# A change to a kernel

A Trainium2 kernel in raw Bass. Each change is traced through the code before it is run; then its result is given, and at the end why.

## The inputs

From the reference program:

~~~python
D_MODEL = 1024
BATCH = 1
SEQ = 512
DEPTH = 1
MEM_LEN = 256
MIX_WIDTH = D_MODEL
GDN_HEADS = 4
GDN_HEAD_DIM = 128
GDN_WIDTH = GDN_HEADS * GDN_HEAD_DIM
CFM_WIDTH = MIX_WIDTH - GDN_WIDTH
GDN_SHORT_CONV = 4
CHUNK = 64
CFM_KERNEL = 31
XATTN_HEADS = 4
XATTN_HEAD_DIM = D_MODEL // XATTN_HEADS
D_FF = 2816
FFN_CONV = 3
EPS = 1e-6
IN_COLS = 4 * GDN_WIDTH + 2 * GDN_HEADS + 2 * CFM_WIDTH
DEPTH_2 = 2
N_A_LAYERS = DEPTH_2 // 2
N_B_LAYERS = DEPTH_2 - N_A_LAYERS
RET_HEADS = 4
RET_QK_DIM = 256
RET_V_DIM = 512
RET_WIDTH = RET_HEADS * RET_V_DIM
RET_QK_WIDTH = RET_HEADS * RET_QK_DIM
RET_CHUNK = 128
ROPE_BASE = 10000.0
SB_HEADS = 8
SB_QK_DIM = 128
SB_V_DIM = 256
SB_QK_WIDTH = SB_HEADS * SB_QK_DIM
SB_WIDTH = SB_HEADS * SB_V_DIM
SB_BLOCK = 128
_drawn_inputs = setup_inputs
def setup_inputs(seed=0):
    out = dict(first_inputs(seed))
    for name, value in second_inputs(seed + 1).items():
        if name != "x":
            out[name + "_2"] = value
    return out
def setup_inputs(seed=0):
    import zlib
    import numpy as np
    out = dict(_drawn_inputs(seed))
    spreads = {}
    factors = {'cfm_ln_b': 3.114,
     'ffn_conv_b': 2.749,
     'ret_norm_post_2': 5.823,
     'kv_norm_2': 6.609,
     'sb_norm_pre_2': 6.175,
     'sb_norm_post_2': 6.991}
    for name, (base, spread) in spreads.items():
        noise = np.random.default_rng([zlib.crc32(name.encode()), seed]).standard_normal(out[name].shape)
        drawn = base * np.exp(spread * noise) if base else spread * noise
        out[name] = __import__('jax').numpy.asarray(drawn.astype(out[name].dtype))
    for name, factor in factors.items():
        out[name] = (out[name] * factor).astype(out[name].dtype)
    return out
~~~

## The kernel

This version passes the check below. Parts that the changes do not touch are left out, as marked.

~~~python
from contextlib import ExitStack
import numpy as np
import concourse.bass as bass
from concourse import mybir
F32 = mybir.dt.float32
F32R = mybir.dt.float32r
ALU = mybir.AluOpType
ACT = mybir.ActivationFunctionType
AXX = mybir.AxisListType.X
T = 512
NB = 4
EPS = 1e-6
# ... lines 13 to 25 left out
class Sig:
    def __init__(self, sem, step=1):
        self.sem, self.step, self.n, self.value, self.dry = sem, step, 0, {}, True
    def __call__(self, key):
        self.n += self.step
        assert self.value.get(key, self.n) == self.n and (self.dry != (key in self.value)), (self.sem.name, key)
        self.value[key] = self.n
        return self.sem, self.step
    def __getitem__(self, key):
        return self.sem, (self.value.get(key, 1) if self.dry else self.value[key])
class Lane:
    def __init__(self, e):
        self.e, self.had = e, {}
    def wait_ge(self, sem, value):
        if self.had.get(sem.name, 0) < value:
            self.had[sem.name] = value
            self.e.wait_ge(sem, value)
# ... lines 43 to 45 left out
    def wait_ge(self, *a, **k):
        return self
# ... lines 48 to 52 left out
class Halves:
    def __init__(self, first, last):
        self.both = first, last
# ... lines 56 to 80 left out
def qkv_tile(n):
    return (4, 8, 0)[n % 6 // 2] + 2 * (n // 6) + n % 2
def weight_order():
    o = []
    for p in range(2):
        o += [("wqkv", qkv_tile(6 * p + i)) for i in range(6)]
# ... lines 87 to 112 left out
def program(nc, A, out):
    root = ExitStack()
    with root:
        def sem(n):
            return root.enter_context(nc.semaphore(n))
# ... lines 118 to 140 left out
        SQ = [alloc(root, f"sq{i}", [128, T]) for i in range(2)]
# ... lines 142 to 147 left out
        KQ = KM[:].rearrange("p (a b) m -> p a (b m)", b=2)
        VM = QK0[:].rearrange("p a t -> p (a t)").rearrange("p (b c) -> p b c", b=2)
        with ExitStack() as ph:
# ... lines 151 to 160 left out
            CA = [alloc(ph, f"ca{i}", [128, T]) for i in range(2)]
# ... lines 162 to 180 left out
        with ExitStack() as ph:
            UP = [alloc(ph, f"up{i}", [128, T + 4]) for i in range(4)]
            UC = [alloc(ph, f"uc{i}", [128, T]) for i in range(4)]
        with ExitStack() as ph:
            CS = alloc(ph, "cs", [128, 2, T])
# ... lines 186 to 258 left out
        d_prm, d_prs, d_cst, d_wab, d_mem, d_cm, d_ch, d_cs, d_dd, d_sb = (
            sig("d_" + n, 16) for n in ("prm", "prs", "cst", "wab", "mem", "cm", "ch", "cs", "dd", "sb"))
# ... lines 261 to 266 left out
        sq, sa, cs, ms, pw, dg, rw, rb, hs = (
            sig(n) for n in ("squares", "square_sums", "col_sums", "mean_sq", "rstd", "diag", "row_bcast", "rb_copy", "h_sums"))
        zero, hvp, yr = sig("zeroed"), sig("h_pool"), sig("y_rstd")
        cv, cva = sig("conv_tap"), sig("conv_act")
# ... lines 271 to 273 left out
        gmm, gdv, gac, ggp = (sig(n) for n in ("gdn_ps", "gdn_vec", "gdn_act", "gdn_pool"))
# ... lines 275 to 285 left out
        signals = [d_prm, d_prs, xsum, d_cst, d_wab, d_mem, d_cm, d_ch, d_cs, d_dd, d_sb, *d_x, *d_h, *d_w, hi, lo, used, xh, xl,
                   x2h, x2l, sq, sa, cs, ms, pw, dg, rw, rb, hs, zero, hvp, yr, cv, cva, wabh, wabl, lgt, lgp, dcv, dca, vtp, vts,
# ... lines 288 to 297 left out
        gpb = {}
# ... lines 299 to 335 left out
        def tensor_program(e):
# ... lines 337 to 351 left out
            def beat():
                bg.tick()
                fg.tick()
                side.tick()
# ... lines 356 to 422 left out
            def h_sum(b, k, hf, first):
# ... lines 424 to 435 left out
                t.then_inc(*cs(("h", b, k, hf)))
# ... lines 437 to 457 left out
            one(PS[7][:], ONE[:], xsq(0), True, True).then_inc(*cs("x"))
# ... lines 459 to 506 left out
            def chain(p):
# ... lines 508 to 512 left out
                for h in range(2):
# ... lines 514 to 517 left out
                    if h:
                        t.then_inc(*gmm((p, "cs", 1)))
# ... lines 520 to 546 left out
                for n_ in range(5):
# ... lines 548 to 556 left out
                    if n_ in (1, 2):
# ... lines 558 to 560 left out
                        for tb in range(NB):
                            t = one(b[:, tb:tb + 1], SQ[h][:, tb * 128:tb * 128 + 128], ONE[:, 0:1], tb == 0, True)
                        t.then_inc(*gmm((p, "cs", 0, h)))
# ... lines 564 to 655 left out
            def mem():
                b = bank(3)
                for k in range(8):
# ... lines 659 to 663 left out
                    t.then_inc(*cs(("m", k)))
# ... lines 665 to 698 left out
            def cfm_norm():
# ... lines 700 to 714 left out
                for c in range(4):
                    pe.wait_ge(*lnq[c])
                    for tb in range(NB):
                        t = one(b[:, tb:tb + 1], SQ[c % 2][:, tb * 128:tb * 128 + 128], ONE[:, 0:1],
# ... lines 719 to 727 left out
            def gdn_out(p):
                yield
                b = bank(4)
                for h in range(2):
                    pe.wait_ge(*onq[(p, h)])
                    for tb in range(NB):
                        t = one(b[:, 4 * h + tb:4 * h + tb + 1], SQ[h][:, tb * 128:tb * 128 + 128], ONE[:, 0:1],
                                h == 0 and tb == 0, True)
                t.then_inc(*onp((p, "cs")))
# ... lines 737 to 761 left out
            def y_sums(b, hf):
# ... lines 763 to 766 left out
                for k in range(apart, 8):
                    pe.wait_ge(*sq[("y", b, k, hf)])
                    t = one(t7, ONE[:], half(SQ, k % 4), False, k == 7)
                t.then_inc(*cs(("y", b, hf)))
# ... lines 771 to 1079 left out
        def scalar_program(e):
# ... lines 1081 to 1083 left out
            def beat(n=1):
                for _ in range(n):
                    bg.tick()
                    fg.tick()
                    side.tick()
                    gp.tick()
# ... lines 1090 to 1101 left out
            def y_square(b, k, src, *after):
# ... lines 1103 to 1106 left out
                square(("y", b, k), SQ[(k - 1) % 2][:] if k else SA[:], src, *after)
            def y_half_square(b, k, hf, src, *after):
                if hf:
                    ac.wait_ge(*(sa[("y", b, k)] if k < 7 and b < 5 else cs[("y", b, 0)]))
                else:
                    ac.wait_ge(*sa[("y", b, 3 if k < 6 else 2)])
                square(("y", b, k, hf), half(SQ, k % 4), src, *after)
            def y_rstd(b, hf):
                ac.wait_ge(*zero["eps"])
                ac.wait_ge(*cs[("y", b, hf)])
                if b > 1:
                    ac.wait_ge(*yv[("y", b - 1, "n", 7, 1)])
                e.activation(YR[:, TH[hf]], PS[7][:, TH[hf]], ACT.Ln, scale=1.0 / 1024, bias=EPB[:]).then_inc(
                    *yr((b, hf, "ln")))
                ac.wait_ge(*yr[(b, hf, "ln")])
                e.activation(YR[:, TH[hf]], YR[:, TH[hf]], ACT.Exp, scale=-0.5).then_inc(*yr((b, hf)))
            def h_square(b, k, hf):
                if hf:
                    ac.wait_ge(*(sa if k in H_PAIR[b] else cs)[("h", b, k, 0)])
                ac.wait_ge(*hv[(b, k, hf)])
                square(("h", b, k, hf), hsq(k), H[:, k, TH[hf]])
            def tile_hi(b, k, hf, g, dst, s, key, free):
                ac.wait_ge(*hv[(b, k, hf)])
                ac.wait_ge(*free)
                e.activation(dst[:, k, TH[hf]], H[:, k, TH[hf]], ACT.Copy, scale=prm(g[0], g[1] + k)).then_inc(
                    *s((key, k, hf)))
            ac.wait_ge(*d_prm["prm"])
            e.preload_act_table_set("natural_log_exp_and_others")
            for k in range(8):
                ac.wait_ge(*d_x[k][k])
                e.activation(XH[:, k, :], xt(k), ACT.Copy, scale=prm("norm_g", k)).then_inc(*xh(("x", k)))
                for n in {0: (1,), 1: (2,), 3: (3,), 7: (4,)}.get(k, ()):
                    ahead(n)
                square(("x", k), xsq(k), xt(k))
            ac.wait_ge(*d_wab["wab"])
            e.activation(WABH[:], WAB, ACT.Copy).then_inc(*wabh(0))
            ac.wait_ge(*zero["eps"])
            ac.wait_ge(*cs["x"])
            e.activation(RB[:], PS[7][:], ACT.Ln, scale=1.0 / 1024, bias=EPB[:]).then_inc(*yr(("x", "ln")))
            ac.wait_ge(*yr[("x", "ln")])
            e.activation(RB[:], RB[:], ACT.Exp, scale=-0.5).then_inc(*yr("x"))
            ac.wait_ge(*d_prs["prs"])
            def conv_act(n):
                p, tile = n // 6, qkv_tile(n)
                dst = hd(R2[p], n % 2) if tile >= 8 else QKS[p][:, (2 if tile >= 4 else 0) + n % 2, :]
                ac.wait_ge(*cv[(n, 3)])
                if p == 0:
                    ac.wait_ge(*xl[("x", 7)])
                e.activation(dst, CA[n % 2][:], ACT.Silu).then_inc(*cva(tile))
            def decay():
                yield
                yield
                ac.wait_ge(*dcv["cum"])
                e.activation(sv(5), sv(3), ACT.Exp).then_inc(*dca("eg"))
                ac.wait_ge(*dcv["rest"])
                e.activation(sv(7), sv(7), ACT.Exp).then_inc(*dca("ekd"))
                yield
                yield
                for p in range(2):
                    for h in range(2):
                        if p and h == 0:
                            relu_exp(0)
                        ac.wait_ge(*dcv[("diff", p, h)])
                        e.activation(hd(R4[p], h), PS[6 + h][:], ACT.Exp).then_inc(*dca(("ea", p, h)))
                        yield
                relu_exp(1)
                for _ in range(2):
                    yield
            def relu_exp(p):
                ac.wait_ge(*dcv[("diff", p, 1)])
                e.activation(UA[p], UA[p], ACT.Relu, scale=-1.0).then_inc(*dca(("relu", p)))
                ac.wait_ge(*dca[("relu", p)])
                e.activation(UA[p], UA[p], ACT.Exp, scale=-1.0).then_inc(*dca(("dec", p)))
            def chain(p):
                QK = QKS[p]
                def squared(n, dst):
                    ac.wait_ge(*cva[(n // 2) * 4 + 2 * p + n % 2])
                    e.activation(dst, QK[:, n, :], ACT.Square).then_inc(*gac((p, "sq", n)))
                for _ in range(0 if p else 2):
                    yield
                for h in range(2):
                    squared(2 + h, hd(R3[p], h))
                for _ in range(6):
                    yield
                ac.wait_ge(*gmm[(p, "tl")])
                e.activation(UT[p], PS[KBANK[p][0]][:], ACT.Copy).then_inc(*gac((p, "tl", 0)))
                yield
                for n_ in range(5):
                    if n_ < 2:
                        if p:
                            ac.wait_ge(*gmm[(0, "cs", 0, n_)])
                        squared(n_, SQ[n_][:])
                    yield
                    if n_ < 4:
                        ac.wait_ge(*gmm[(p, "tx", n_)])
                        e.activation(UT[p], PS[KBANK[p][0]][:], ACT.Copy).then_inc(*gac((p, "tl", n_ + 1)))
                    yield
                yield
                for h in range(2):
                    ac.wait_ge(*gmm[(p, "u", h)])
                    e.activation(hd(R3[p], h), PS[KBANK[p][h]][:], ACT.Copy).then_inc(*gac((p, "u", h)))
                yield
                for par in range(2):
                    ac.wait_ge(*gmm[(p, "w", par)])
                    dst = R1[p].rearrange("p (g q c) -> p g q c", q=2, c=64)[:, :, par, :]
                    e.activation(dst, g3(PS[KBANK[p][par]][:]), ACT.Copy).then_inc(*gac((p, "w", par)))
                yield
                for _ in range(16):
                    yield
                for h in range(2):
                    ac.wait_ge(*gmm[(p, "o", 7)])
                    e.activation(QK[:, h, :], PS[6 + h][:], ACT.Copy).then_inc(*gac((p, "ot", h)))
            def mem():
                for k in range(8):
                    ac.wait_ge(*d_mem["mem"])
                    e.activation(MXH[:, k, :], mt(k), ACT.Copy, scale=prm("mem_g", k)).then_inc(*memh(("m", k)))
                    if k >= 2:
                        ac.wait_ge(*cs[("m", k - 2)])
                    e.activation(MSQR[k % 2], mt(k), ACT.Square).then_inc(*memq(k))
                    yield
                for _ in range(3):
                    yield
            tmps = [KQ[:, 2, :], KQ[:, 3, :]]
            def taps_gp(c):
                for j in range(31):
                    w = prm("cw", c * 31 + j)
                    src = CP[:, c, 2 + j:2 + j + T]
                    ac.wait_ge(*glv[(c, "glu")])
                    if j == 0:
                        e.activation(ACC[:, c, :], src, ACT.Identity, scale=w, bias=prm("cb", c)).then_inc(*tpa((c, 0)))
                    else:
                        if j >= 3:
                            ac.wait_ge(*tpp[(c, j - 2)])
                        elif c == ON_GP[1]:
                            ac.wait_ge(*tpp[(ON_GP[0], 28 + j)])
                        if "switch" in gpb:
                            ac.wait_ge(*cva[11])
                        gpb[("tmp", c, j)], gpb["last"] = tmps[j % 2], (c, j)
                        e.activation(tmps[j % 2], src, ACT.Copy, scale=w).then_inc(*tpa((c, j)))
                    yield
            gpb.pop("switch", 0)
            ahead(7)
            ahead(8)
            for n in range(3):
                conv_act(n)
            ac.wait_ge(*dcv["ab1"])
            e.activation(sv3(2), ab[:, :, 4:8], ACT.Sigmoid).then_inc(*dca("beta"))
            e.preload_act_table_set("natural_log_exp_and_others")
            e.activation(LNC[:, 12:16], PRM[:, PCOL["alog"]:PCOL["alog"] + 4], ACT.Exp).then_inc(*dca("ea"))
            e.activation(sv3(0), ab[:, :, 0:4], ACT.Abs).then_inc(*dca("abs"))
            ac.wait_ge(*dca["abs"])
            e.activation(sv(0), sv(0), ACT.Exp, scale=-1.0).then_inc(*dca("exp"))
            ac.wait_ge(*dca["exp"])
            e.activation(sv(0), sv(0), ACT.Ln, bias=1.0).then_inc(*dca("ln"))
            conv_act(3)
            ahead(9)
            side.add(decay())
            beat(3)
            ahead(10)
# ... lines 1266 to 1292 stand in the diff
                beat(2)
                ahead(25 + m)
            def cfm_norm():
                yield
                yield
                for c in range(4):
                    ac.wait_ge(*lnv[("xc", c)])
                    ac.wait_ge(*(lnp[("var", c - 2)] if c >= 2 else onp[(0, "cs")]))
                    e.activation(SQ[c % 2][:], ACC[:, c, :], ACT.Square).then_inc(*lnq(c))
                yield
                yield
            def cfm_tail(c):
                ac.wait_ge(*lnv[("sc", c)])
                e.activation(ACC[:, c, :], ACC[:, c, :], ACT.Silu, bias=prm("lb", c)).then_inc(*lna(c))
                ac.wait_ge(*lna[c])
                ac.wait_ge(*used[39])
                e.activation(X2H[:, 4 + c, :], ACC[:, c, :], ACT.Copy).then_inc(*x2h(("2mix", 4 + c)))
            def gdn_out(p):
                ac.wait_ge(*(lnp[("var", 3)] if p else gmm[(1, "cs", 0, 1)]))
                for h in range(2):
                    ac.wait_ge(*gac[(p, "ot", h)])
                    e.activation(SQ[h][:], QKS[p][:, h, :], ACT.Square).then_inc(*onq((p, h)))
                for _ in range(5):
                    yield
            def head_hi(k):
                ac.wait_ge(*onv[(k // 2, "fin", k % 2)])
                e.activation(X2H[:, k, :], GT[:, k, :], ACT.Copy).then_inc(*x2h(("2mix", k)))
            def mem_v(cg, j):
                for tb in range(2):
                    ac.wait_ge(*used[j + 3 if tb else (j + 3, 0)])
                    ac.wait_ge(*onv[(0, "fin", 1)])
                    ac.wait_ge(*pw["mem"])
                    e.activation(VM[:, tb, cg * 512:cg * 512 + 512], PS[2 * cg + tb][:],
                                 ACT.Copy, scale=LNC[:, 2 + tb:3 + tb]).then_inc(*vma((cg, tb)))
            for c in range(4):
                beat(3)
                ahead(33 + c)
                ac.wait_ge(*gtv[c])
                e.activation(GT[:, c, :], GT[:, c, :], ACT.Silu).then_inc(*gta(c))
                if c == 1:
                    bg.drain()
                    side.drain()
                    side.add(gdn_out(0))
            gp.drain()
            side.add(cfm_norm())
            for g in range(4):
                beat(2)
                ahead(min(37 + g, 39))
            mem_v(0, 32)
            ahead(40)
            head_hi(0)
            head_hi(1)
            fg.drain()
            side.add(gdn_out(1))
            for g in range(4):
                beat(2)
                ahead(min(41 + g, 43))
            mem_v(1, 36)
            ahead(44)
            side.drain()
            for k in WOUT_K:
                if k >= 4:
                    cfm_tail(k - 4)
                if k in (2, 3):
                    head_hi(k)
                beat()
            def y_first(y, b, m, j, bk, src_used=None):
                ac.wait_ge(*used[j])
                if b:
                    y_square(b, m, PS[bk][:])
                e.activation(Y[:, m, :], PS[bk][:], ACT.Copy).then_inc(*ya((y, m)))
            def y_half(b, m, hf, j, mt=1):
                if b < 3:
                    src = PS[y_bank(m, hf)][:, 0:256]
                    ac.wait_ge(*used[fin(j, m, hf, mt)])
                    y_half_square(b, m, hf, src)
                    e.activation(Y[:, m, TH[hf]], src, ACT.Copy).then_inc(*ya((f"y{b}", m, hf)))
                else:
                    s, key = y_done(b, m, hf)
# ... lines 1372 to 1649 left out
                    sout(p - 1)
                    flow["hold"] = False
                    j += 4
                for part in ("gv" if p == 3 else "vg"):
                    for i in range(4):
                        beat(2)
                        ahead(j + i + (4 if p == 3 and part == "v" and i == 3 else 5))
                        if part == "g":
                            ac.wait_ge(*stv[("g", p, i)])
                            e.activation(GS[:, i, :], GS[:, i, :], ACT.Silu).then_inc(*sta(("g", p, i)))
                            flow["g"].add((p, i))
                    if part == "v":
                        if p == 3:
                            for tb in (1, 3):
                                ac.wait_ge(*used[j + 3 if tb == 3 else (j + 3, tb)])
                                ac.wait_ge(*stm[("o", p - 1, 1, 1)])
                                e.activation(VS[:, tb, :], PS[SVB[p][tb]][:], ACT.Copy,
                                             scale=RC[:, tb:tb + 1]).then_inc(*sta(("v", p, tb)))
                            ahead(j + 8)
                        flow["v"].add(p)
                    j += 4
            while len(bg.todo) > 1:
                bg.tick()
            sout(3)
            boundary(5, j, 0, [], 2)
        def vector_program(e):
            ve = Lane(e)
            bg, fg, side, tp = Side(), Side(), Side(), Side()
            st = {"lo": 0}
            def beat(n=1, taps=1):
                for _ in range(n):
                    bg.tick()
                    fg.tick()
                    side.tick()
                    tp.ticks(taps)
            def low(n):
                while st["lo"] < min(n, NS):
                    j = st["lo"]
                    ve.wait_ge(*hi[j])
                    e.tensor_tensor(SL[j % NSPL][:], RAW[j % NRAW][:], SH[j % NSPL][:].bitcast(F32),
                                    ALU.subtract).then_inc(*lo(j))
                    st["lo"] += 1
            def diag(dst, n, col):
                return e.tensor_tensor(dst.rearrange("p (a b) -> p a b", b=128), bm(IDN[:], n), bc(col, 128), ALU.mult)
            def mean_sq(key, n=NB):
                ve.wait_ge(*cs[(*key, h_heads(key[1])[-1], 1)])
                e.tensor_scalar(MSQ[:, 0:n], PS[4][:, 0:n], 1.0 / 1024, EPS, ALU.mult, ALU.add).then_inc(*ms(key))
            def rstd_diag(key):
                ve.wait_ge(*pw[key])
                diag(DG[:], NB, RC[:, 0:NB]).then_inc(*dg(key))
            def row_copy(key):
                ve.wait_ge(*rw[key])
                e.tensor_copy(RB[:], PS[HRB[key[1]]][:]).then_inc(*rb(key))
            ve.wait_ge(*d_prm["prm"])
            for k in range(8):
                ve.wait_ge(*xh[("x", k)])
                e.scalar_tensor_tensor(XL[:, k, :], xt(k), prm("norm_g", k), XH[:, k, :].bitcast(F32), ALU.mult,
                                       ALU.subtract).then_inc(*xl(("x", k)))
                if k:
                    ve.wait_ge(*sq[("x", k)])
                    if k > 1:
                        ve.wait_ge(*xsum[k - 1])
                    e.tensor_tensor(xsq(0), xsq(0), xsq(k), ALU.add).then_inc(*xsum(k))
                for n in {0: (1,), 1: (2,), 3: (3,), 7: (4,)}.get(k, ()):
                    low(n)
            ve.wait_ge(*wabh[0])
            e.tensor_tensor(WABL[:], WAB, WABH[:].bitcast(F32), ALU.subtract).then_inc(*wabl(0))
            ve.wait_ge(*d_cst["one"])
            ve.wait_ge(*d_prs["prs"])
            def conv(n, j, bk):
                tile = qkv_tile(n)
                C = CA[n % 2]
                ve.wait_ge(*used[j])
                ve.wait_ge(*yr["x"])
                ve.wait_ge(*(cv[(n - 1, 3)] if n else zero["pad"]))
                e.tensor_tensor(PAD[:, 4:4 + T], PS[bk][:], RB[:], ALU.mult).then_inc(*cv((n, 0)))
                ve.wait_ge(*cv[(n, 0)])
                if n >= 2:
# ... lines 1728 to 1734 stand in the diff
            def decay():
                yield
                yield
                ve.wait_ge(*gmm["cum"])
                e.tensor_copy(SMV[:, 80:112], PS[6][:, 0:32]).then_inc(*dcv("cum"))
                ve.wait_ge(*dcv["cum"])
                e.tensor_tensor(sv(7), sv(4), sv(3), ALU.subtract).then_inc(*dcv("rest"))
                yield
                ve.wait_ge(*gmm["g16"])
                e.tensor_copy(G16, PS[6][0:16, 0:128]).then_inc(*dcv("g16"))
                yield
                for p in range(2):
                    for h in range(2):
                        ve.wait_ge(*gmm[("grow", p, h)])
                        b = PS[6 + h]
                        for par in range(2):
                            R = RR[par]
                            t = e.tensor_tensor(g3(UA[p][R, h * 256:h * 256 + 256]),
                                                b[R, :].rearrange("p (b q c) -> p b q c", q=2, c=64)[:, :, par, :],
                                                bc(sv3(3)[:, :, 2 * p + h][R], 64), ALU.subtract)
                            if par:
                                t.then_inc(*dcv(("diff", p, h)))
                        yield
                for _ in range(2):
                    yield
            def chain(p):
                QK = QKS[p]
                A_, B_ = (PS[i] for i in KBANK[p])
                for _ in range(2 if p else 4):
                    yield
                ve.wait_ge(*gmm[(p, "cs", 1)])
                e.tensor_scalar(smp(p, MSQK), A_[:, 0:8], 1.0, EPS, ALU.mult, ALU.add).then_inc(*gdv((p, "msk")))
                yield
                ve.wait_ge(*ggp[(p, "rk")])
                e.tensor_tensor(smp(p, FJ), smp(p, RQK), smp(p, RQK), ALU.mult).then_inc(*gdv((p, "rk2")))
                ve.wait_ge(*gdv[(p, "rk2")])
                ve.wait_ge(*dca["beta"])
                e.tensor_tensor(hb(smp(p, FJ)), hb(smp(p, FJ)), by_head(2, p), ALU.mult).then_inc(*gdv((p, "fj")))
                ve.wait_ge(*gdv[(p, "fj")])
                ve.wait_ge(*dca["ekd"])
                e.tensor_tensor(hb(smp(p, FK)), hb(smp(p, FJ)), by_head(7, p), ALU.mult).then_inc(*gdv((p, "fk")))
                yield
                for h in range(2):
                    ve.wait_ge(*vtp[(p, h)])
                    ve.wait_ge(*ggp[(p, "nk")])
                    e.tensor_tensor(h3(R1[p], h), A_[:].rearrange("p (b c) -> p b c", c=128),
                                    bc(smp(p, NK)[:, 4 * h:4 * h + 4], 128), ALU.mult).then_inc(*vts((p, h)))
                    if h == 0:
                        yield
                ve.wait_ge(*gmm[(p, "kk")])
                ve.wait_ge(*ggp[(p, "ul")])
                e.tensor_tensor(UL[p], UL[p], B_[:], ALU.mult).then_inc(*gdv((p, "lt")))
                ve.wait_ge(*d_ch["ch"])
                ve.wait_ge(*gdv[(p, "lt")])
                e.scalar_tensor_tensor(g3(UTT[p]), g3(UL[p]), -1.0, bm(csh["m1t"], 8), ALU.mult, ALU.mult).then_inc(
                    *gdv((p, "tta")))
                ve.wait_ge(*gdv[(p, "tta")])
                e.tensor_tensor(g3(UTT[p]), g3(UTT[p]), bm(csh["id64"], 8), ALU.add).then_inc(*gdv((p, "tt", 0)))
                yield
                yield
                for n_ in range(5):
                    ve.wait_ge(*gmm[(p, "lt", n_)])
                    e.scalar_tensor_tensor(g3(UX[p]), g3(A_[:]), -1.0, bm(csh["id64"], 8), ALU.mult, ALU.add).then_inc(
                        *gdv((p, "xx", n_)))
                    if n_ in (1, 2):
                        h = n_ - 1
                        ve.wait_ge(*gmm[(p, "cs", 0, h)])
                        e.tensor_scalar(smp(p, MSQK + 1)[:, 4 * h:4 * h + 4], B_[:, 0:4], 1.0, EPS, ALU.mult,
                                        ALU.add).then_inc(*gdv((p, "msq", h)))
                    if n_ == 3:
                        ve.wait_ge(*gmm[(p, "qk")])
                        e.tensor_tensor(UA[p], UA[p], B_[:], ALU.mult).then_inc(*gdv((p, "at")))
                    if n_ == 4:
                        ve.wait_ge(*ggp[(p, "rq")])
                        e.tensor_tensor(smp(p, C2), smp(p, RQK + 1), smp(p, RQK + 1), ALU.mult).then_inc(
                            *gdv((p, "c2")))
                    if n_ >= 3:
                        h = n_ - 3
                        ve.wait_ge(*gmm[(p, "qk")])
                        ve.wait_ge(*dca[("ea", p, h)])
                        e.tensor_tensor(QK[:, h, :], QK[:, h, :], hd(R4[p], h), ALU.mult).then_inc(*gdv((p, "qe", h)))
                        e.tensor_copy(EG[p][:, h, :], hd(R4[p], h)[:, 63:T:64]).then_inc(*gdv((p, "eg", h)))
                    yield
                    ve.wait_ge(*gmm[(p, "tx" if n_ < 4 else "tt", n_)])
                    e.tensor_copy(UTT[p], B_[:]).then_inc(*gdv((p, "tt", n_ + 1)))
                    yield
                for h in range(2):
                    ve.wait_ge(*gmm[(p, "keys", h)])
                    ve.wait_ge(*gdv[(p, "fk")])
                    ve.wait_ge(*gdv[(p, "eg", 1)])
                    ve.wait_ge(*dca["eg"])
                    b3 = (A_, B_)[h][:].rearrange("p (b c) -> p b c", c=128)
                    e.tensor_tensor(h3(R2[p], h), b3, bc(sv3(5)[:, :, 2 * p + h], 128), ALU.mult)
                    e.tensor_tensor(h3(R4[p], h), b3, bc(smp(p, FK)[:, 4 * h:4 * h + 4], 128), ALU.mult).then_inc(
                        *gdv((p, "keys", h)))
                yield
                yield
                yield
                VN = QK[:, 2:4, :].rearrange("p h (b c) -> p h b c", c=128)
                U4 = v4(R3[p])
                for n in range(8):
                    tb, R = n // 2, RR[n % 2]
                    ve.wait_ge(*gac[(p, "u", 1)])
                    ve.wait_ge(*gmm[(p, "ws", n)])
                    e.tensor_tensor(VN[R, :, tb, :], U4[R, :, tb, :],
                                    A_[R, 0:256].rearrange("p (h c) -> p h c", h=2), ALU.subtract).then_inc(
                        *gdv((p, "vn", n)))
                    yield
                    if n < 7:
                        ve.wait_ge(*gmm[(p, "kv", n)])
                        ve.wait_ge(*(gdv[(p, "s", n - 1)] if n else ggp[(p, "s0")]))
                        for h in range(2):
                            t = e.scalar_tensor_tensor(SS[:, h, :], SS[:, h, :], EG[p][:, h, n:n + 1],
                                                       B_[:, h * 128:h * 128 + 128], ALU.mult, ALU.add)
                            if h:
                                t.then_inc(*gdv((p, "s", n)))
                    yield
            def mem():
                for k in range(8):
                    ve.wait_ge(*memh[("m", k)])
                    e.scalar_tensor_tensor(MXL[:, k, :], mt(k), prm("mem_g", k), MXH[:, k, :].bitcast(F32), ALU.mult,
                                           ALU.subtract).then_inc(*meml(("m", k)))
                    yield
                ve.wait_ge(*cs[("m", 7)])
                e.tensor_scalar(LNC[:, 0:2], PS[3][:, 0:2], 1.0 / 1024, EPS, ALU.mult, ALU.add).then_inc(*ms("mem"))
                yield
                ve.wait_ge(*pw["mem"])
                diag(DG[:, 0:256], 2, LNC[:, 2:4]).then_inc(*dg("mem"))
                yield
                ve.wait_ge(*rw["mem"])
                ve.wait_ge(*dcv["cum"])
                e.tensor_copy(MRB, PS[3][:, 0:256]).then_inc(*rb("mem"))
                yield
            def taps(c):
                for q in range(31):
                    w = prm("cw", c * 31 + q)
                    src = CP[:, c, 2 + q:2 + q + T]
                    if q == 0:
                        ve.wait_ge(*glv[(c, "glu")])
                        ve.wait_ge(*zero["cp"])
                        ve.wait_ge(*xl[("x", 7)])
                        e.tensor_scalar(ACC[:, c, :], src, w, prm("cb", c), ALU.mult, ALU.add).then_inc(*tpd((c, q)))
                    else:
                        ve.wait_ge(*tpd[(c, q - 1)])
                        e.scalar_tensor_tensor(ACC[:, c, :], src, w, ACC[:, c, :], ALU.mult, ALU.add).then_inc(
# ... lines 1880 to 1891 stand in the diff
            ve.wait_ge(*dcv["ab"])
# ... lines 1893 to 1898 stand in the diff
            ve.wait_ge(*dcv["soft"])
            ve.wait_ge(*dca["ea"])
            e.scalar_tensor_tensor(sv3(1), sv3(1), -1.0, bm(LNC[:, 12:16], 4), ALU.mult, ALU.mult).then_inc(*dcv("g"))
            low(8)
            side.add(decay())
# ... lines 1904 to 1922 stand in the diff
                    ve.wait_ge(*cs[("m", 7)])
                e.tensor_tensor(cp, PS[GLB[c][1]][:], RB[:], ALU.mult).then_inc(*glv((c, "cp")))
                ve.wait_ge(*glv[(c, "cp")])
                ve.wait_ge(*gla[c])
                e.tensor_tensor(cp, cp, VF[:], ALU.mult).then_inc(*glv((c, "glu")))
                low(j + 5)
                if c not in ON_GP:
                    tp.add(taps(c))
# ... lines 1931 to 1937 stand in the diff
                    fg.add(chain(1))
            glu(2, 16)
            glu(3, 18)
            for m in range(8):
                beat(2, 2)
                ve.wait_ge(*used[20 + m])
                ve.wait_ge(*rb["mem"])
                if m == 0:
                    ve.wait_ge(*gmm[(0, "w", 1)])
                if m >= 4:
                    ve.wait_ge(*tpp[gpb["switch"]])
                e.tensor_tensor(KM[:, m, :], PS[m % 2][:, 0:256], MRB, ALU.mult).then_inc(*kmv(m))
                low(24 + m)
            def cfm_norm():
                ve.wait_ge(*lnp["mean"])
                e.tensor_scalar(LNC[:, 4:8], PS[5][:, 0:NB], 1.0 / 512, None, ALU.mult).then_inc(*lnv("mean"))
                ve.wait_ge(*lnv["mean"])
                diag(DG[:], NB, LNC[:, 4:8]).then_inc(*lnv("mdiag"))
                yield
                for c in range(4):
                    ve.wait_ge(*lnp["mrow"])
                    e.tensor_tensor(ACC[:, c, :], ACC[:, c, :], PS[5][:], ALU.subtract).then_inc(*lnv(("xc", c)))
                yield
                ve.wait_ge(*lnp[("var", 3)])
                e.tensor_scalar(LNC[:, 4:8], PS[5][:, 0:NB], 1.0 / 512, EPS, ALU.mult, ALU.add).then_inc(*lnv("var"))
                ve.wait_ge(*pw["ln"])
                diag(DG[:], NB, LNC[:, 8:12]).then_inc(*lnv("vdiag"))
                yield
                yield
            def gdn_out(p):
                QK = QKS[p]
                yield
                ve.wait_ge(*onp[(p, "cs")])
                ve.wait_ge(*gdv[(p, "c2")])
                e.scalar_tensor_tensor(OLN[:, 0:8], PS[4][:, 0:8], 128.0 ** -2, smp(p, C2), ALU.mult,
                                       ALU.mult).then_inc(*onv((p, "ms")))
                ve.wait_ge(*onv[(p, "ms")])
                e.tensor_scalar(OLN[:, 0:8], OLN[:, 0:8], 1.0, EPS, ALU.mult, ALU.add).then_inc(*onv((p, "eps")))
                ve.wait_ge(*pw[("on", p)])
                e.scalar_tensor_tensor(OLN[:, 8:16], OLN[:, 8:16], 128.0 ** -0.5, smp(p, RQK + 1), ALU.mult,
                                       ALU.mult).then_inc(*onv((p, "rs")))
                for h in range(2):
                    ve.wait_ge(*onv[(p, "rs")])
                    diag(DG[:], NB, OLN[:, 8 + 4 * h:12 + 4 * h]).then_inc(*onv((p, "dg", h)))
                    yield
                    ve.wait_ge(*onp[(p, "row", h)])
                    e.scalar_tensor_tensor(QK[:, h, :], QK[:, h, :], prm("gn"), PS[4][:], ALU.mult, ALU.mult).then_inc(
                        *onv((p, "nrm", h)))
                    ve.wait_ge(*onv[(p, "nrm", h)])
                    ve.wait_ge(*gta[2 * p + h])
                    e.tensor_tensor(GT[:, 2 * p + h, :], QK[:, h, :], GT[:, 2 * p + h, :], ALU.mult).then_inc(
                        *onv((p, "fin", h)))
                    yield
            def head_lo(k):
                ve.wait_ge(*x2h[("2mix", k)])
                e.tensor_tensor(X2L[:, k, :], GT[:, k, :], X2H[:, k, :].bitcast(F32), ALU.subtract).then_inc(
                    *x2l(("2mix", k)))
            for c in range(4):
                beat(3)
                ve.wait_ge(*used[28 + c])
                e.tensor_tensor(GT[:, c, :], PS[c % 2][:], RB[:], ALU.mult).then_inc(*gtv(c))
                low(32 + c)
                if c == 1:
                    bg.drain()
                    side.drain()
                    side.add(gdn_out(0))
            tp.drain()
            side.add(cfm_norm())
            for g in range(4):
                beat(2)
                low(36 + g)
            head_lo(0)
            head_lo(1)
            fg.drain()
            side.add(gdn_out(1))
            for g in range(4):
                beat(2)
                low(40 + g)
# ... lines 2016 to 2150 left out
            def up(part, a0, i, j):
                U, C, ch = UP[i % 4], UC[i % 4], a0 + i // 2 + 22 * (i % 2)
# ... lines 2153 to 2162 left out
                e.tensor_scalar(C[:], U[:, 2:2 + T], prm("fw", ch * 3), prm("fb", ch), ALU.mult, ALU.add).then_inc(
                    *ffv(("t", part, i, 0)))
                ve.wait_ge(*ffv[("t", part, i, 0)])
                e.scalar_tensor_tensor(C[:], U[:, 3:3 + T], prm("fw", ch * 3 + 1), C[:], ALU.mult, ALU.add).then_inc(
                    *ffv(("t", part, i, 1)))
                ve.wait_ge(*ffv[("t", part, i, 1)])
                e.scalar_tensor_tensor(C[:], U[:, 4:4 + T], prm("fw", ch * 3 + 2), C[:], ALU.mult, ALU.add).then_inc(
                    *ffv(("c", part, i)))
                if i % 2:
# ... lines 2172 to 2174 left out
                    e.tensor_tensor(A_[:], A_[:], C[:], ALU.mult).then_inc(*ffv(("m", part, i)))
# ... lines 2176 to 2215 left out
            def rot(h, q):
# ... lines 2217 to 2220 left out
                ve.wait_ge(*d_cs["cs"])
# ... lines 2222 to 2474 left out
        def pool_program(e):
            po = Lane(e)
            bg, fg, side, gp = Side(), Side(), Side(), Side()
            def beat(n=1):
                for _ in range(n):
                    bg.tick()
                    fg.tick()
                    side.tick()
                    gp.tick()
# ... lines 2484 to 2488 left out
            def add_squares(b):
                for k in range(1, 7 if b < 5 else 4):
# ... lines 2491 to 2494 left out
                    e.tensor_tensor(SA[:, c], SA[:, c], SQ[(k - 1) % 2][:] if k < 4 else half(SQ, k % 4),
                                    ALU.add).then_inc(*sa(("y", b, k)))
            def half_squares(b):
                for k in range(8):
# ... lines 2499 to 2501 left out
                    for m in (k + 4,) if k < 3 and b in Y_ADD else ():
                        po.wait_ge(*sq[("y", b, m, 1)])
                        po.wait_ge(*sa[("y", b, m - 1, 1) if m > 4 else ("y", b, 3)])
                        e.tensor_tensor(SA[:, TH[1]], SA[:, TH[1]], half(SQ, m % 4), ALU.add).then_inc(*sa(("y", b, m, 1)))
# ... lines 2506 to 2555 left out
            def taps(c):
                yield
                for q in range(1, 31):
# ... lines 2559 to 2561 left out
                    e.tensor_tensor(ACC[:, c, :], ACC[:, c, :], gpb[("tmp", c, q)], ALU.add).then_inc(*tpp((c, q)))
# ... lines 2563 to 2573 left out
            for c in range(2):
                beat(6)
                if c in ON_GP:
                    gp.add(taps(c))
# ... lines 2578 to 2581 left out
            for c in (2, 3):
                beat(6)
                if c in ON_GP:
                    gp.add(taps(c))
# ... lines 2586 to 2629 left out
        def sync_program(e):
# ... lines 2631 to 2662 left out
            for j in range(NRAW + 1, NS):
# ... lines 2664 to 2668 left out
                if j == last_dn + 7:
                    sy.wait_ge(*x2l[("2f2", 5)])
                    e.dma_start(CS[:], A["rope"]).then_inc(*d_cs("cs"))
# ... lines 2672 to 2789 left out
~~~

## The check

Each version is built for the chip and then run in the instruction-level simulator with its race detector on. The run must end, and the outputs must be finite and agree with the reference within bounds. A version can fail by a data race, a semaphore race, a deadlock, NaN or inf, wrong values, a read of memory that it has not written, or a refusal by the build. The simulator fills memory that was never written with NaN and refuses most reads of bytes that still belong to an earlier tile. The race detector takes semaphore waits and drains, with what follows from them, as order. Queue order serves between TensorE's matmuls and transposes, except in the row-tile case below; on another engine it does not order a compute instruction's write after an earlier compute instruction's read, whatever the distance. It also counts as data races, when nothing orders them, two engines on one PSUM bank and 32-partition quadrant, reads included; two matmuls from different row tiles of one tiling mode into one bank and quadrant; and two Pool instructions in which different Q7 cores both read or both write the same 16 partitions, the cores being counted from each operand's start partition. A wait on an engine's compute instruction covers its earlier compute instructions. Most reads of SBUF or PSUM bytes last written under another tensor's name are refused, padding included.

## Change 1, to the kernel above

~~~diff
--- before.py
+++ after.py
@@ -1266,27 +1266,34 @@
             bg.add(chain(0))
             side.add(mem())
             def glu(c, j):
-                beat(3)
+                beat(2)
+                if c == 2:
+                    conv_act(11)
+                    gpb["switch"] = gpb["last"]
+                    tmps[:] = [CA[0][:], CA[1][:]]
+                beat()
                 ahead(j + 5)
                 if c == 0:
                     conv_act(4)
-                    conv_act(5)
                 ac.wait_ge(*glv[(c, "sg")])
                 e.activation(VF[:], VF[:], ACT.Sigmoid).then_inc(*gla(c))
-                beat(3)
+                beat(2)
+                if c == 0:
+                    conv_act(5)
+                beat()
                 ahead(j + 6)
                 if c in ON_GP:
                     gp.add(taps_gp(c))
             glu(0, 6)
             glu(1, 8)
             for n in range(6, 12):
-                beat(3)
+                beat(2)
+                if n > 6:
+                    conv_act(n - 1)
+                beat()
                 ahead(9 + n)
-                conv_act(n)
                 if n == 8:
                     fg.add(chain(1))
-            gpb["switch"] = gpb["last"]
-            tmps[:] = [CA[0][:], CA[1][:]]
             glu(2, 16)
             glu(3, 18)
             for m in range(8):
@@ -1728,7 +1735,9 @@
                     ve.wait_ge(*cva[qkv_tile(n - 2)])
                 e.tensor_scalar(C[:], PAD[:, 1:1 + T], prm("gconv", tile * 4), None, ALU.mult).then_inc(
                     *cv((n, "t", 0)))
-                for q in (1, 2, 3):
+            def conv_taps(n, taps):
+                tile, C = qkv_tile(n), CA[n % 2]
+                for q in taps:
                     ve.wait_ge(*cv[(n, "t", q - 1)])
                     e.scalar_tensor_tensor(C[:], PAD[:, 1 + q:1 + q + T], prm("gconv", tile * 4 + q), C[:], ALU.mult,
                                            ALU.add).then_inc(*cv((n, "t", q) if q < 3 else (n, 3)))
@@ -1880,12 +1889,15 @@
                             *tpd((c, q)))
                     yield
             conv(0, 0, 0)
+            conv_taps(0, (1, 2, 3))
             low(5)
             conv(1, 1, 1)
+            conv_taps(1, (1, 2, 3))
             ve.wait_ge(*lgp["ab"])
             e.tensor_tensor(ABT, PS[4][0:8, :], RB[0:8, :], ALU.mult).then_inc(*lgt(0))
             low(6)
             conv(2, 2, 2)
+            conv_taps(2, (1, 2, 3))
             low(7)
             ve.wait_ge(*lgp["tok"])
             e.tensor_copy(SMV[:, 0:32], PS[7][:, 0:32]).then_inc(*dcv("ab"))
@@ -1893,6 +1905,7 @@
             av = ab[:, :, 0:4]
             e.tensor_tensor(av, av, bm(PRM[:, PCOL["dtb"]:PCOL["dtb"] + 4], 4), ALU.add).then_inc(*dcv("ab1"))
             conv(3, 3, 3)
+            conv_taps(3, (1, 2, 3))
             ve.wait_ge(*dca["ln"])
             ve.wait_ge(*dcv["ab1"])
             e.scalar_tensor_tensor(sv3(1), av, 0.0, sv3(0), ALU.max, ALU.add).then_inc(*dcv("soft"))
@@ -1904,19 +1917,25 @@
             beat(2)
             conv(4, 4, 5)
             beat()
-            conv(5, 5, 0)
             low(9)
             bg.add(chain(0))
             side.add(mem())
+            def tapped(n):
+                for i in range(3):
+                    beat()
+                    if n is not None and i < 2:
+                        conv_taps(n, ((1, 2), (3,))[i])
             def glu(c, j):
-                beat(3)
+                tapped({0: 4, 2: 11}.get(c))
+                if c == 0:
+                    conv(5, 5, 0)
                 ve.wait_ge(*used[j])
                 ve.wait_ge(*lgp["tok"])
                 if c:
                     ve.wait_ge(*glv[(c - 1, "glu")])
                 e.tensor_tensor(VF[:], PS[GLB[c][0]][:], RB[:], ALU.mult).then_inc(*glv((c, "sg")))
                 low(j + 4)
-                beat(3)
+                tapped(None if c else 5)
                 cp = CP[:, c, 32:32 + T]
                 ve.wait_ge(*used[j + 1])
                 if c == 3:
@@ -1931,7 +1950,7 @@
             glu(0, 6)
             glu(1, 8)
             for n in range(6, 12):
-                beat(3)
+                tapped(n - 1 if n > 6 else None)
                 conv(n, 4 + n, n % 2)
                 low(8 + n)
                 if n == 8:
~~~

### Trace

1. The hunks in order.
 - Scalar, `glu`: `beat(3)` becomes `beat(2)` plus `beat()`. `conv_act(11)` and the switch of `tmps` to `CA[0]`, `CA[1]` move inside `glu(2)`. `conv_act(5)` moves to the second group of beats of `glu(0)`.
 - Scalar, the loop over n = 6..11: `conv_act(n)` after the beats becomes `conv_act(n - 1)` after two of the three beats. The switch after the loop is removed. Semaphore `cva`, buffers CA, R2, QKS.
 - Vector, `conv`: split into PAD write plus tap 0, and `conv_taps(n, taps)`. PAD, CA, semaphore `cv`.
 - Vector prologue: `conv_taps(0..3, (1, 2, 3))` follow their `conv` directly.
 - Vector, `tapped(n)`: three beats with taps (1, 2) after the first and (3,) after the second. `conv(5, 5, 0)` moves into `glu(0)`, and PS[0] is read later.
 - Vector, the loop: `tapped(n - 1 if n > 6 else None)` before `conv(n, 4 + n, n % 2)`.

2. Is every convolution still finished on the vector engine, in order? conv 0..3 are each followed by all three taps. conv(4) is followed by `tapped(4)` at the head of `glu(0)`, since `{0: 4, 2: 11}.get(0)` is 4. Then comes conv(5), then `tapped(None if c else 5)`, which is `tapped(5)`. `glu(1)` passes None twice. At n = 6 nothing is tapped and conv(6) runs; n = 7 taps 6; and so on to n = 11, which taps 10 and then runs conv(11). `glu(2)` taps 11. Each conv(n) has among its opening waits `ve.wait_ge(*(cv[(n - 1, 3)] if n else zero["pad"]))`, and for n > 0 that increment always precedes it in the vector program. So the vector side does not wait on its own future.

3. Are PAD and C held correctly between the parts? Tap q waits `cv[(n, "t", q - 1)]`, and tap 0 waits `cv[(n, 0)]`. PAD is next written by conv(n + 1), after `cv[(n, 3)]`. CA[n % 2] is rewritten by conv(n + 2), after `cva[qkv_tile(n - 2)]` in that call's terms. Each tap's operands stay SBUF operands as before. This closes at those waits.

4. Does the vector engine wait on a scalar `conv_act` that now comes too late? conv(11) waits `cva[qkv_tile(9)]`. The scalar program issues conv_act(9) at n = 10, after its second beat. That conv_act needs `cv[(9, 3)]`, which the vector program produces in `tapped(9)` at n = 10, before conv(10) and conv(11). No cycle arises from this pair alone.

5. The tile numbers matter because `cva` is keyed by tile. `qkv_tile(n)` is `(4, 8, 0)[n % 6 // 2] + 2 * (n // 6) + n % 2`:
 - n = 4 gives 0, n = 5 gives 1;
 - n = 6 gives 6, n = 7 gives 7;
 - n = 8 gives 10, n = 9 gives 11;
 - n = 10 gives 0 + 2 + 0 = 2, n = 11 gives 3.
 `cva` counts by one in issue order, so the value for tile 2 is 11 (conv_act(0) to conv_act(10)) and for tile 3 it is 12.

6. Who waits for those on the scalar engine itself? `squared(n, dst)` does: `ac.wait_ge(*cva[(n // 2) * 4 + 2 * p + n % 2])`. For p = 0, n = 0 and 1 it takes tiles 0 and 1; for p = 1, n = 0 and 1 it takes tiles 2 and 3. Does each such wait still follow its conv_act?

 For chain(0), added to `bg` before `glu(0)`: two yields, then `squared(2)`, `squared(3)` on tick 3 (tiles 4 and 5, long issued). Six yields fill ticks 3 to 8, "tl" is tick 9, and `squared(0)` is tick 10. conv_act(4) is issued after tick 3 and conv_act(5) after tick 5. This closes in order.

7. chain(1), on the scalar engine, is added to `fg` at the end of trip n = 8, and `fg` holds nothing else there. With p = 1 there are no leading yields.
 - Tick 1: `squared(2)` and `squared(3)`, waiting tiles 6 and 7, then the first of the six yields.
 - Ticks 2 to 6: the other yields.
 - Tick 7: the "tl" copy, then a yield.
 - Tick 8: n_ = 0, `squared(0, SQ[0][:])`, waiting `cva[2]`.
 - Tick 9: the "tx" copy.
 - Tick 10: n_ = 1, `squared(1, SQ[1][:])`, waiting `cva[3]`.

8. Those ticks are set against the new loop, three per trip.
 - n = 8: conv_act(7) is issued before the add, so tick 1 is satisfied.
 - n = 9: ticks 1, 2, conv_act(8), tick 3.
 - n = 10: ticks 4, 5, conv_act(9), tick 6.
 - n = 11: ticks 7, 8, conv_act(10), tick 9.
 - `glu(2)`: ticks 10, 11, conv_act(11), the switch, tick 12.

 Tick 8 thus emits a wait for `cva` at 11 while the scalar program has issued only conv_act(0) to conv_act(9), ten increments. The eleventh is conv_act(10), which stands behind that wait in the same stream.

9. In the earlier text n = 10 ran ticks 4 to 6 and then conv_act(10), so tick 8 came after it. conv_act(11) came after tick 9 and tick 10 followed. The old order had one tick to spare for tile 2 and none for tile 3; the new order moves conv_act(10) two ticks later and conv_act(11) two ticks later.

10. Could anything else release the wait? `cva` is incremented only by `e.activation(dst, CA[n % 2][:], ACT.Silu).then_inc(*cva(tile))` in the scalar program, among printed lines. `Lane.wait_ge` drops a wait only when `had` already covers the value. No earlier scalar wait covers 11. The `Sig` assertion looks at increments, not at whether a wait precedes its increment, and a second pass reads the recorded value. Each engine has one instruction stream and a wait on it holds what follows, so the scalar engine waits on itself. The body of `Side.tick` is left out. The count assumes one generator step per tick, and the name `ticks(taps)` for several agrees.

11. Tick 10 has the same fault independently: it wants tile 3 (value 12) while conv_act(11) comes only after tick 11. So even a one-tick shift in how `add` starts a generator would leave this one blocked.

12. The remaining places, briefly. `ac.wait_ge(*cva[11])` after the switch covers conv_act(9) only. The reads of CA[0] and CA[1] by conv_act(10) and conv_act(11) would need other waits before `taps_gp` overwrites them. In the old text the wait of tick 10 on tile 3 came before that tick's `gp.tick()`. In the new text that wait sits before conv_act(11) and never completes, so the question of a race is reached only after the hang. The later read of PS[0] by conv(5) depends on TensorE lines that are left out.

13. Weighing: the self-wait at tick 8 in trip n = 11 depends on no timing and is met on every schedule. The one at tick 10 follows it. The scalar engine should stop at `squared(0)` of chain(1). The vector engine, which needs later `cva` and `gac` counts, and TensorE then stop as well. The forecast is a deadlock.

Verdict before the run: it deadlocks (chance of passing: 3 in 100).

### Result

The version deadlocked.

~~~text
DeadlockException: Deadlock detected!
simulate(): machine quiescent with 15 timeline(s) still parked — deadlock:
  Core 0: ACT waits for an instruction of its own.
  Core 0: ACT is stuck at I-10214 (Activation, kernel.py:1184): conv_act (Sem146) is 10 and must be >= 11. ACT I-10218 (Activation, kernel.py:1155) would add 1, but comes 2 instructions after this wait, on the same engi
~~~

## Trying a fix

Steps 8 and 11 found this: ACT holds `conv_act` at 10, needs 11, and I-10218, cut after "engi", stands behind I-10214. Both query squares of `chain(1)` must follow their Silus yet precede "tx" 1 and 2. The switched taps should also wait for tile 3, not tile 11.

~~~diff
--- before.py
+++ after.py
@@ -1192,13 +1192,19 @@
                 e.activation(UT[p], PS[KBANK[p][0]][:], ACT.Copy).then_inc(*gac((p, "tl", 0)))
                 yield
+                def query(h):
+                    if p:
+                        ac.wait_ge(*gmm[(0, "cs", 0, h)])
+                    squared(h, SQ[h][:])
                 for n_ in range(5):
-                    if n_ < 2:
-                        if p:
-                            ac.wait_ge(*gmm[(0, "cs", 0, n_)])
-                        squared(n_, SQ[n_][:])
+                    if n_ == 0 and not p:
+                        query(0)
+                    if n_ == 1 + p:
+                        query(1)
                     yield
                     if n_ < 4:
                         ac.wait_ge(*gmm[(p, "tx", n_)])
                         e.activation(UT[p], PS[KBANK[p][0]][:], ACT.Copy).then_inc(*gac((p, "tl", n_ + 1)))
+                    if n_ == 0 and p:
+                        query(0)
                     yield
                 yield
@@ -1241,5 +1247,5 @@
                             ac.wait_ge(*tpp[(ON_GP[0], 28 + j)])
                         if "switch" in gpb:
-                            ac.wait_ge(*cva[11])
+                            ac.wait_ge(*cva[3])
                         gpb[("tmp", c, j)], gpb["last"] = tmps[j % 2], (c, j)
                         e.activation(tmps[j % 2], src, ACT.Copy, scale=w).then_inc(*tpa((c, j)))
~~~

For p = 1 the squares move to the end of tick 9 and the start of tick 12, behind conv_act(10) and conv_act(11), and still ahead of the waits for "tx" 1 and 2. The wait for `cva[3]` orders tap writes into CA after both Silu reads. The main risk is a cross-engine wait in the left-out TensorE beats, or a PS[0] reuse that the hang hid. A pass is likely. Chance of passing: 77 in 100.

The patched version passed the check.

The pass confirms that both squares can wait at ticks 9 and 12 without blocking; no chip ran the patched version. It cures the fault and keeps the delayed `conv_act` calls, giving up only the earlier places of the two squares in `chain(1)`. That they "must" precede "tx" 1 and 2 rests partly on left-out TensorE lines. The `cva[3]` hunk was not tested alone, and on the tick count it adds no wait: `squared(1)` in tick 12's `fg.tick()` already waits for tile 3 before `gp.tick()`, so `Lane.wait_ge` drops the taps' wait. The order of the tap writes into CA after both Silu reads comes from `squared(1)`, not from that hunk.

## Why change 1 failed

The deciding rule comes from the code and the message: a wait cannot be met by an increment later in its own engine's stream. A chip would hang too, since the Trainium skill's PSUM page calls the ScalarE queue strict FIFO. In the kernel before the change, conv_act(10) followed tick 6 and conv_act(11) followed tick 9, ahead of ticks 8 and 10.

The trace in hindsight. Steps 5, 7 and 8 decided it and hold. Step 13's aside that the vector engine needs later `cva` counts has no support in the printed code: its last printed wait on `cva` is that of conv(11), for tile 11 at value 10, which had been reached. Step 8's tick count assumed one generator step per tick, because the body of `Side.tick` is left out; the result agrees with it. The second fault, in steps 8 and 11, is confirmed by count but was not run alone; the patched version does not have it, since `squared(1)` sits at tick 12. Step 12's open doubt about CA after the switch is answered there by the wait for tile 3. Its PS[0] doubt rests on left-out TensorE lines; the patched version's pass shows no fault there.

To carry over. When a change delays an increment among generator ticks on one engine, count the ticks of every generator on that same engine that waits on it, and check that each wait is still issued after its own increment.
